# A change to a kernel

A Trainium2 kernel in raw Bass. Each change is traced through the code before it is run; then its result is given, and at the end why.

## The inputs

From the reference program:

~~~python
D_MODEL = 1024
BATCH = 1
SEQ = 1024
DEPTH = 1
DEC_BATCH = 8
DEC_SEQ = 4
PAST_LEN = 1024
PAGE_SIZE = 128
HEAD_DIM = 64
NSA_HEADS = 8
NSA_GROUPS = 2
NSA_HPG = NSA_HEADS // NSA_GROUPS
RET_HEADS = 4
RET_DK = 64
RET_DV = 64
MEM_HEADS = 4
N_MEM = 256
CMP_BLK = 32
CMP_STRIDE = 16
CMP_HID = 256
SLC_BLK = 64
N_SEL = 16
WINDOW = 512
Q_BLK = 128
RET_CHUNK = 128
N_EXPERTS = 32
TOP_K = 4
D_FF = 1024
SWIGLU_LIMIT = 7.0
SWIGLU_ALPHA = 1.702
MOE_BLK = 128
EPS = 1e-6
NEG = -1e30
BIG = 1e9
ROPE_BASE = 10000.0
SLC_RATIO = SLC_BLK // CMP_STRIDE
CMP_OVL = CMP_BLK // CMP_STRIDE - 1
NSA_Q_COLS = NSA_HEADS * HEAD_DIM
NSA_KV_COLS = 2 * NSA_GROUPS * HEAD_DIM
NSA_GATE_COLS = 3 * NSA_HEADS
RET_QK_COLS = RET_HEADS * RET_DK
RET_V_COLS = RET_HEADS * RET_DV
MEM_Q_COLS = MEM_HEADS * HEAD_DIM
SPLIT_SIZES = (NSA_Q_COLS, NSA_KV_COLS, NSA_KV_COLS, NSA_KV_COLS, NSA_GATE_COLS,
               RET_QK_COLS, RET_QK_COLS, RET_V_COLS, RET_V_COLS, MEM_Q_COLS)
~~~

The reference program's inputs, by name, type and shape:

~~~text
x_prompt: float32 [1, 1024, 1024]
x_sample: float32 [8, 4, 1024]
mem_prompt: float32 [1, 256, 1024]
cache_cmp_kv: float32 [1, 80, 128, 2, 2, 64]
cache_slc_kv: float32 [1, 80, 128, 2, 2, 64]
cache_win_kv: float32 [1, 8, 512, 2, 2, 64]
state_ret: float32 [1, 8, 4, 64, 64]
cache_mem_kv: float32 [1, 8, 256, 2, 4, 64]
page_table: int32 [8, 8]
norm1_g: float32 [1, 1024]
w_in: float32 [1, 1024, 2584]
q_norm_g: float32 [1, 64]
k_norm_cmp_g: float32 [1, 64]
k_norm_slc_g: float32 [1, 64]
k_norm_win_g: float32 [1, 64]
cmp_pe_k: float32 [1, 32, 64]
cmp_w1_k: float32 [1, 2048, 256]
cmp_w2_k: float32 [1, 256, 64]
cmp_pe_v: float32 [1, 32, 64]
cmp_w1_v: float32 [1, 2048, 256]
cmp_w2_v: float32 [1, 256, 64]
ret_norm_g: float32 [1, 64]
mem_norm_g: float32 [1, 1024]
w_mem_kv: float32 [1, 1024, 512]
mem_q_norm_g: float32 [1, 64]
mem_k_norm_g: float32 [1, 64]
w_out: float32 [1, 1024, 1024]
norm2_g: float32 [1, 1024]
w_router: float32 [1, 1024, 32]
b_router: float32 [1, 32]
w_up: float32 [1, 32, 1024, 2048]
b_up: float32 [1, 32, 2048]
w_down: float32 [1, 32, 1024, 1024]
b_down: float32 [1, 32, 1024]
~~~

## The kernel

This version passes the check below. Parts that the changes do not touch are left out, as marked.

~~~python
import concourse.bass as bass
from concourse import mybir
from contextlib import ExitStack
ALU = mybir.AluOpType
ACT = mybir.ActivationFunctionType
AX = mybir.AxisListType
F32 = mybir.dt.float32
BF16 = mybir.dt.bfloat16
I32 = mybir.dt.int32
P = 128
D = 1024
KC = D // P
S = 1024
PT = S // P
DB, QS = 8, 4
SR = DB * QS
T = S + SR
NT = PT + 1
HD = 64
G, HPG = 2, 4
NMEM = 256
MT = NMEM // P
IN = 2584
# ... lines 24 to 26 left out
NCMP = 63
HID = 256
PAGES, PAGE = 8, 128
POOL_PAGES = (1, 4, 7)
ACT_PAGES = (2, 5)
WIN = 512
NE, TOPK, FF = 32, 4, 1024
# ... lines 34 to 46 left out
def shape_tables():
# ... lines 48 to 79 left out
    for pair in range(2):
# ... lines 81 to 87 left out
    ds = np.zeros((P, 4, SR))
# ... lines 89 to 94 left out
    for half in range(2):
# ... lines 96 to 112 left out
    at, packed = {}, []
# ... lines 114 to 117 left out
    for names in (early, late + tuple(n for n in tab if n not in early + late)):
        cols, off = [], 0
# ... lines 120 to 123 left out
        packed.append(np.ascontiguousarray(np.concatenate(cols, 1)))
# ... lines 125 to 132 left out
    pass
def rows(t):
    return SR if t == PT else P
# ... lines 136 to 149 stand in the diff
    for jt in range(4):
        eng.dma_start(rows_of[:, jt].rearrange("p a (r d) -> p r a d", r=2)[:, r], prompt[:, jt, r]).then_inc(semaphore[0], 16)
def phase_project(nc, k):
    i, o, at, C = k.i, k.o, k.at, k.C
# ... lines 154 to 158 left out
    pg = lambda t: 4 * min(t, NT) + max(t - NT, 0)
    with ExitStack() as ctx:
        sb = lambda n, s, d=F32: ctx.enter_context(nc.sbuf_tensor(n, s, d))
        ps = lambda n, s, d=F32: ctx.enter_context(nc.psum_tensor(n, s, d))
        sem = k.sem
# ... lines 164 to 173 left out
        sTm = k.buT[:].rearrange("p (h n) -> p h n", h=4)
# ... lines 175 to 180 left out
        xT = [ps(f"xTp{j}", [P, 4, P]) for j in range(2)]
# ... lines 182 to 188 left out
        s_x = sem("x_loaded")
# ... lines 190 to 197 left out
        s_out = [sem(f"z_stored{j}") for j in range(2)]
        s_dc, s_g0 = sem("project_dve_chain"), sem("gains_ready")
        s_gr, s_gt = sem("gain_rows_loaded"), sem("gain_rows_turned")
# ... lines 201 to 210 left out
        def _(sp):
            def load_x(t):
                if t >= 1:
                    sp.wait_ge(s_xs, t)
                sp.dma_start(xb[:rows(t), :], xsrc(t)).then_inc(s_x, 16)
# ... lines 216 to 224 left out
            with nc.allow_non_contiguous_dma(reason="gain vectors, small"):
                sp.dma_start(gx[:, 1, :], i["mem_norm_g"].rearrange("l (c p) -> p (l c)", p=P)).then_inc(s_c, 16)
                for j, n in enumerate(("q_norm_g", "mem_q_norm_g")):
                    for half in range(2):
                        sp.dma_start(gq[64 * half:64 * half + 64, j:j + 1], i[n].rearrange("l d -> d l")).then_inc(s_c, 16)
            load_w(2)
            sp.dma_start(C[:, P:], i["tables_a"][:, P:]).then_inc(s_c, 16)
            for j, n in enumerate(("k_norm_slc_g", "k_norm_win_g", "mem_k_norm_g")):
                sp.dma_start(ghead[:, j, :], i[n].broadcast_to([P, HD])).then_inc(s_c, 16)
            sp.dma_start(k.tok[:], i["tokens"]).then_inc(s_c, 16)
            sp.dma_start(k.pages[:], i["page_table"].rearrange("(o b) p -> o (b p)", o=1)).then_inc(s_c, 16)
            for n in range(3, len(SL)):
                load_w(n)
            for t in range(NA):
                if t == 2:
                    with nc.allow_non_contiguous_dma(reason="position encodings and gain, small"):
                        for j, n in enumerate(("k", "v")):
                            sp.dma_start(k.pe_c[:, j, :], i[f"cmp_pe_{n}"][0].rearrange("(c r) d -> (r d) c", r=2)).then_inc(k.s_enc, 16)
                        for half in range(2):
                            sp.dma_start(k.gkc[64 * half:64 * half + 64, :], i["k_norm_cmp_g"].rearrange("l d -> d l")).then_inc(k.s_enc, 16)
# ... lines 245 to 249 left out
                if t == PT:
                    for j in range(2):
                        sp.wait_ge(s_out[j], stored(PT - 2 + j))
# ... lines 253 to 266 left out
                elif t == PT:
# ... lines 268 to 271 left out
                else:
                    if t == NT:
                        sp.wait_ge(s_o, PT)
                        sp.wait_ge(s_pt, pg(PT) + 4)
                        wk = i["cmp_w1_k"][0].rearrange("(c p) h -> p c h", p=P)
                        sp.dma_start(k.buT[:].rearrange("p (c h) -> p c h", h=HID), wk[:, 13:15]).then_inc(k.s_key_w, 16)
                        sp.dma_start(k.bdT[:].rearrange("p (c h) -> p c h", h=HID), wk[:, 15:16]).then_inc(k.s_key_w, 16)
# ... lines 279 to 285 stand in the diff
            for t in range(NA):
                R, zz = rows(t), z[t % 2]
# ... lines 288 to 297 left out
                if t == PT:
                    for j in range(2):
                        pool.wait_ge(s_out[j], stored(PT - 2 + j))
# ... lines 301 to 307 stand in the diff
            def pre(t):
                R = rows(t)
# ... lines 310 to 312 left out
                for c in range(KC):
                    mm = nc.tensor.transpose(xT[c // 4][:, c % 4, :R], xs[:R, c * P:(c + 1) * P], ident[:R, :R])
                mm.then_inc(s_xT, 1)
            def project(t):
                R = rows(t)
# ... lines 318 to 387 left out
            def retention_scores(t):
                pe.wait_ge(s_ptev, pg(t) + 4)
# ... lines 390 to 418 left out
            nc.tensor.transpose(oR[:, 0:KC], gain_rows, ident[:KC, :KC]).then_inc(s_gt, 1)
# ... lines 420 to 429 left out
        def _(act):
            def pre(t):
                R = rows(t)
                act.wait_ge(s_x, 16 * (t + 1))
# ... lines 434 to 438 left out
            def evict_z(t):
# ... lines 440 to 444 left out
                for n, (c0, cn) in enumerate(slices(t)):
                    s = zs(t) + n
                    act.wait_ge(s_zmm, s + 1)
                    if n == 0 and t >= 2:
                        act.wait_ge(s_out[t % 2], stored(t - 2))
# ... lines 450 to 452 left out
                        else:
                            act.wait_ge(s_pt, pg(t - 1))
                            act.wait_ge(s_rot, min(t - 1, NT))
                    nc.scalar.copy(zz[:R, c0:c0 + cn], zp[s % 2][:R, :cn]).then_inc(s_zev, 1)
# ... lines 457 to 463 left out
            def evict_sample():
# ... lines 465 to 468 left out
                act.wait_ge(s_out[t % 2], stored(t - 2))
                act.wait_ge(s_pool, t - 1)
                act.wait_ge(s_o, t - 1)
                for n in range(4):
                    nc.scalar.copy(zz[:SR, 512 * n:512 * n + 512], zp[0][32 * n:32 * n + 32, :]).then_inc(s_zev, 1)
# ... lines 474 to 480 left out
            def squares(t):
# ... lines 482 to 485 left out
                elif t >= 1:
                    act.wait_ge(s_pt, pg(t - 1) + (2 if t - 1 < NT else 1))
# ... lines 488 to 496 left out
            def evict_post(t, step):
# ... lines 498 to 500 left out
                if step == 2:
                    act.wait_ge(s_pt, g + 1)
                    if t >= NT:
                        nc.scalar.copy(k.mkT[:, :, (t - NT) * P:(t - NT + 1) * P], pt[g % 2][:, 0:2, :]).then_inc(s_ptev, 1)
# ... lines 505 to 511 left out
                if step == 3 and t < NT:
                    act.wait_ge(s_pt, g + 3)
                    nc.scalar.copy(k.rT[:, 0:4, :R], pt[g % 2][:, :, :R]).then_inc(s_ptev, 1)
                    act.wait_ge(s_pt, g + 4)
                    nc.scalar.copy(k.rT[:, 4:6, :R], pt[(g + 1) % 2][:, 0:2, :R]).then_inc(s_ptev, 1)
# ... lines 517 to 530 left out
        def _(dve):
            n_dc = [0]
            def link(ins):
                n_dc[0] += 1
                ins.then_inc(s_dc, 1)
                dve.wait_ge(s_dc, n_dc[0])
# ... lines 537 to 551 left out
            def norm(t):
# ... lines 553 to 556 left out
                nc.vector.tensor_scalar(hss[:R, 0, :], hss[:R, 0, :], 1.0 / HD, EPS, ALU.mult, ALU.add).then_inc(s_hms, 1)
# ... lines 558 to 578 left out
                if t >= 1:
                    dve.wait_ge(s_pt, pg(t))
# ... lines 581 to 594 left out
            def retention(t):
                dve.wait_ge(s_sT, t + 1)
                nc.vector.tensor_tensor(sTm, sTp[:], C[:, at["dmaskT"]].rearrange("p (h n) -> p h n", h=4), ALU.mult).then_inc(s_sTm, 1)
# ... lines 598 to 609 left out
            dve.wait_ge(s_gt, 1)
# ... lines 611 to 613 left out
            for t in range(NA):
                if t == 1:
                    dve.wait_ge(s_c, 16 * 11)
                    nc.vector.tensor_scalar(gq[:], gq[:], HD ** -0.5, None, ALU.mult).then_inc(s_g0, 1)
# ... lines 618 to 628 left out
def phase_compress(nc, k):
    i, o, at, C, B = k.i, k.o, k.at, k.C, k.B
    SEQ = [("T", 0, 0), ("T", 0, 1), ("M", 0, 0, 0), ("M", 0, 0, 1), ("M", 0, 1, 0), ("M", 0, 1, 1),
           ("M", 1, 0, 0), ("M", 1, 0, 1), ("S", 0, 0), ("S", 0, 1), ("M", 1, 1, 0), ("N", 0, 0), ("M", 1, 1, 1), ("S", 1, 0),
           ("M", 2, 0, 0), ("N", 1, 0), ("M", 2, 0, 1), ("S", 1, 1), ("M", 2, 1, 0), ("S", 2, 0), ("M", 2, 1, 1), ("N", 2, 0), ("S", 2, 1)]
    with ExitStack() as ctx:
# ... lines 635 to 659 stand in the diff
        raw, sq, rt = sb("kc_raw", [P, 252]), sb("kc_sq", [P, 252]), sb("kc_rt", [P, 252])
        tp = [ps(f"ctp{j}", [P, 4, P]) for j in range(3)]
        acc = [ps(f"cacc{j}", [P, 512]) for j in range(2)]
        ret_o = [t[:SR, 0, :].rearrange("p (i n) -> p i n", i=2) for t in tp[1:]]
        kcp, vcp, bp = ps("kcp", [P, 512]), ps("vcp", [P, 512]), ps("cbp", [P, 512])
        s_w = [k.s_key_w, sem("value_weights_loaded")]
        s_s, s_x, s_xo = sem("cmp_small_loaded"), k.s_pairs, k.s_pool_pairs
        s_xa = [None] + [sem(f"act_pairs_loaded{j}") for j in range(2)]
        s_t, s_te = sem("pairs_transposed"), [sem("pairs_evicted_dve"), sem("pairs_evicted_act")]
        s_b, s_be = sem("pe_bias_done"), sem("pe_bias_evicted")
        s_m, s_g = sem("hidden_done"), sem("gelu_done")
# ... lines 671 to 674 left out
        s_l, s_z, s_q, s_rs, s_rm, s_ro, s_rd = (sem("state_loaded"), sem("qxi_zeroed"), sem("qxi_spread"), sem("s_ret_scores"),
                                                 sem("s_ret_masked"), sem("s_ret_out"), sem("s_ret_delta"))
        s_sg, s_rms, s_rrt, s_st, s_out, s_gt = (sem("silu_sigmoid"), sem("ret_mean_square"), sem("ret_root"), sem("state_updated"),
                                           sem("state_stored"), sem("gates_ready_ret"))
# ... lines 679 to 695 stand in the diff
            sp.dma_start(B[:, 0:first_b], i["tables_b"][:, 0:first_b]).then_inc(s_tb, 16)
            for done, value in k.z_stored:
                sp.wait_ge(done, value)
# ... lines 699 to 719 stand in the diff
            for e in range(2):
                act.dma_start(k.value_w[e], wv[:, e:12:2]).then_inc(s_w[1], 16)
            for op, gi, kv, *half in SEQ:
                nb = SRC[gi][1]
                if op == "T":
                    act.wait_ge(s_t, 2 * kv + 2)
                    nc.scalar.copy(by_phase(xT[kv][:, 1, :]), in_order(tp[(2 * kv + 1) % 3])).then_inc(s_te[1], 1)
                if (op, gi, kv) == ("T", 0, 1):
                    for done, value in k.z_stored:
                        act.wait_ge(done, value)
# ... lines 730 to 751 stand in the diff
                    nc.scalar.activation(sq[:, :nn], raw[:, :nn], ACT.Square).then_inc(s_sq, 1)
                    act.wait_ge(s_ms, gi + 1)
                    nc.scalar.activation(rt[:, :nn], rt[:, :nn], ACT.Sqrt).then_inc(s_rt, 1)
# ... lines 755 to 759 left out
        def _(pe):
            ident = C[:, at["ident"]]
            def retention():
# ... lines 763 to 778 left out
                mm.then_inc(s_rd, 1)
# ... lines 780 to 784 left out
            for op, gi, kv, *half in SEQ:
                b0, nb = SRC[gi]
                if op == "T":
                    if kv == 0:
                        pe.wait_ge(s_x[0], 64)
                        pe.wait_ge(s_xo[0], 64)
# ... lines 791 to 798 left out
                if op == "M" and gi == 0:
                    hh = half[0]
# ... lines 801 to 813 left out
                    if n >= 2:
                        pe.wait_ge(s_g, n - 1)
                    for jj in range(16):
                        c0 = 64 * (jj % 8) + jj // 8
                        mm = nc.tensor.matmul(acc[n % 2][:, :126].rearrange("p (g n) -> p g n", n=NCMP),
                                              w1[kv][jj][:, hh * P:hh * P + P], xT[kv][:, :, c0:c0 + NCMP], start=(jj == 0), stop=(jj == 15))
                    mm.then_inc(s_m, 1)
                    if hh == 0:
# ... lines 822 to 826 left out
                    if kv == 1 and hh == 1:
                        retention()
# ... lines 829 to 859 stand in the diff
                            pe.wait_ge(s_kc, gi)
                        for g in range(G):
                            for hh in range(2):
                                mm = nc.tensor.matmul(kcp[64 * g:64 * g + 64, :nb * NCMP].rearrange("p (b n) -> p b n", n=NCMP),
                                                      w2[:, 0, hh, :], h4(hh)[:, g], start=(hh == 0), stop=(hh == 1))
                        mm.then_inc(s_k, 1)
                    else:
                        if gi >= 1:
                            pe.wait_ge(s_vc, gi)
                        for b in range(nb):
                            for g in range(G):
                                for hh in range(2):
                                    mm = nc.tensor.matmul(vcp[:NCMP, (b * G + g) * HD:(b * G + g + 1) * HD],
# ... lines 873 to 881 left out
        def _(dve):
            n_dc = [0]
            def link(ins):
                n_dc[0] += 1
                ins.then_inc(s_dc, 1)
                dve.wait_ge(s_dc, n_dc[0])
            parts = ((P, slice(0, PT), 0, 4 * PT), (SR, slice(PT, NT), 4 * PT, 4 * NT))
            def sample_operands():
# ... lines 890 to 895 left out
                for h in range(4):
                    last = nc.vector.tensor_tensor(vz[:, h], k.rvs[:, h * 64:h * 64 + 64].unsqueeze(1).broadcast_to([SR, DB, HD]),
                                                   bc(B[:SR, at["ofrow"]], HD), ALU.mult)
                last.then_inc(s_q, 1)
                dve.wait_ge(s_rs, 1)
                dm = B[:SR, at["dmaskTs"]].rearrange("p (i a n) -> p a i n", a=2, i=2)
                so = sTm[:].rearrange("p (i a) n -> p a i n", a=2)
                nc.vector.tensor_tensor(so[:, 0], ret_s[0][:], dm[:, 0], ALU.mult)
                nc.vector.tensor_tensor(so[:, 1], ret_s[1][:], dm[:, 1], ALU.mult).then_inc(s_rm, 1)
# ... lines 905 to 920 stand in the diff
                    last = nc.vector.tensor_copy(k.oret[:SR, PT, :].rearrange("p (i a e) -> p a i e", i=2, a=2)[:, a], ret_o[a][:])
                last.then_inc(s_rc, 1)
                dve.wait_ge(s_rd, 1)
                for m in range(2):
                    f = st[:, m].rearrange("p b e -> p (b e)")
                    last = nc.vector.scalar_tensor_tensor(out=f, in0=f, scalar=C[:, at["decay"]][:, 2 + m:3 + m], in1=ret_d[m][:],
                                                          op0=ALU.mult, op1=ALU.add)
                last.then_inc(s_st, 1)
            def mean_squares():
                for R, ts, a, b in parts:
# ... lines 931 to 933 left out
                    nc.vector.tensor_scalar(ms[:R, a:b], ms[:R, a:b], 1.0 / HD, EPS, ALU.mult, ALU.add).then_inc(s_rms, 1)
            def gates():
                dve.wait_ge(s_sg, 2)
                dve.wait_ge(s_gn, 16)
                for R, ts, a, b in parts:
                    hv = lambda x: x[:R, ts].rearrange("p t (h d) -> p (t h) d", d=64)
                    link(nc.vector.tensor_tensor(k.rg[:R, ts], k.rg[:R, ts], silu[:R, ts], ALU.mult))
                    last = nc.vector.tensor_tensor(hv(k.rg), hv(k.rg), gain[:R].unsqueeze(1).broadcast_to([R, b - a, HD]), ALU.mult)
                last.then_inc(s_gt, 1)
            def normalise():
                dve.wait_ge(s_rrt, 1)
                for R, ts, a, b in parts:
                    hv = lambda x: x[:R, ts].rearrange("p t (h d) -> p (t h) d", d=64)
                    link(nc.vector.reciprocal(ms[:R, a:b], ms[:R, a:b]))
                    link(nc.vector.tensor_tensor(hv(k.oret), hv(k.oret), bc(ms[:R, a:b], HD), ALU.mult))
                    link(nc.vector.tensor_tensor(k.oret[:R, ts], k.oret[:R, ts], k.rg[:R, ts], ALU.mult))
            nc.vector.memset(share[:], 1.0 / 32)
            for op, gi, kv, *half in SEQ:
                b0, nb = SRC[gi]
                nn = nb * NCMP
                if (op, gi, kv) == ("S", 0, 1):
                    mean_squares()
                if (op, gi, kv, half) == ("M", 2, 0, [1]):
# ... lines 957 to 964 stand in the diff
                    dve.wait_ge(s_b, 2 * kv + 2)
                    nc.vector.tensor_copy(bias[:, 2 * kv:2 * kv + 2], bp[:, HID * kv:HID * kv + 2]).then_inc(s_be, 1)
# ... lines 967 to 972 stand in the diff
                    dve.wait_ge(s_k, gi + 1)
                    nc.vector.tensor_copy(raw[:, :nn], kcp[:, :nn]).then_inc(s_raw, 1)
                if op == "S" and kv == 1:
                    dve.wait_ge(s_v, gi + 1)
                    nc.vector.tensor_copy(k.vc[:, b0:b0 + nb, :], vcp[:NCMP, :nb * P].rearrange("p (b x) -> p b x", b=nb)).then_inc(s_vc, 1)
                if op == "N":
# ... lines 979 to 982 left out
                    nc.vector.scalar_tensor_tensor(out=k.kcT[:, b0:b0 + nb, :].rearrange("p b n -> p (b n)"), in0=raw[:, :nn], scalar=gkc[:, 0:1],
                                                   in1=rt[:, :nn], op0=ALU.mult, op1=ALU.mult).then_inc(s_kc, 1)
def phase_prompt(nc, k):
    i, o, at, C, B = k.i, k.o, k.at, k.C, k.B
    wide = lambda x: UNITS[x][1] >= 4 and UNITS[x][0] in ("L", "W")
    win = lambda qt: list(range(max(0, qt - 4), qt + 1))
    UNITS = []
# ... lines 990 to 1021 left out
    with ExitStack() as ctx:
        sb = lambda n, s, d=F32: ctx.enter_context(nc.sbuf_tensor(n, s, d))
        ps = lambda n, s, d=F32: ctx.enter_context(nc.psum_tensor(n, s, d))
        sem = k.sem
# ... lines 1026 to 1038 left out
        s_m, s_sg = sem("masks_ready"), sem("gates_ready")
# ... lines 1040 to 1043 left out
        s_dc, s_out, s_z = sem("prompt_dve_chain"), sem("ret_state_stored"), sem("zero_ready")
# ... lines 1045 to 1050 left out
        def _(sp):
            for h in range(4):
                own = slice(64 * (h % 2), 64 * (h % 2) + 64)
                sp.dma_start(o["ret_p"][0, 0, h], k.Rbd[h // 2][own, own]).then_inc(s_out, 16)
            sp.dma_start(k.slot_dram.rearrange("e (r s) w -> (e r) (s w)", r=4), i["empty_slots"].rearrange("e (r s) w -> (e r) (s w)", r=4)).then_inc(s_out, 16)
            sp.wait_ge(s_z, 1)
            for rows_dram in (k.acc_dram, k.h_dram):
                sp.dma_start(rows_dram[T:T + PAD, :].rearrange("(b p) d -> p b d", p=PAD // 2),
                             zero[:PAD // 2].unsqueeze(1).broadcast_to([PAD // 2, 2, D])).then_inc(s_out, 16)
            load_caches(sp, k, False)
            sp.dma_start(o["win_s"].rearrange("l b s k g d -> (l b) s (k g d)")[:, :WIN - QS, :],
                         i["cache_win_kv"].rearrange("l b s k g d -> (l b) s (k g d)")[:, QS:, :]).then_inc(s_out, 16)
            sp.wait_ge(s_out, 16 * 7 + 16)
            sp.wait_ge(s_t, last_step[("M", PT - 1, 0)] + 1)
# ... lines 1065 to 1074 left out
        def _(pe):
            ident = C[:, at["ident"]]
            def scores(x):
# ... lines 1078 to 1094 left out
                else:
                    kT, first = (k.ksT, 0) if kind == "L" else (k.kwT, win(qt)[0])
# ... lines 1097 to 1242 left out
        def _(dve):
            n_dc = [0]
            def link(ins):
                n_dc[0] += 1
                ins.then_inc(s_dc, 1)
                dve.wait_ge(s_dc, n_dc[0])
# ... lines 1249 to 1328 left out
            for x in range(len(AT)):
                first = x < len(UNITS) and not wide(x) and not (x and wide(x - 1))
# ... lines 1331 to 1344 left out
def load_caches(eng, k, pool):
    for b in range(DB // 2):
        for pg in range(PAGES):
# ... lines 1348 to 1350 left out
            page = eng.value_load(k.pages[0:1, n:n + 1], min_val=0, max_val=k.i["cache_slc_kv"].shape[1] - 1)
# ... lines 1352 to 1367 left out
def phase_sample(nc, k):
    i, o, at, C, B = k.i, k.o, k.at, k.C, k.B
# ... lines 1370 to 1374 left out
    with ExitStack() as ctx:
        sb = lambda n, s, d=F32: ctx.enter_context(nc.sbuf_tensor(n, s, d))
        ps = lambda n, s, d=F32: ctx.enter_context(nc.psum_tensor(n, s, d))
        sem = k.sem
# ... lines 1379 to 1391 left out
        tp = [ps(f"stp{j}", [P, 4, P]) for j in range(3)]
# ... lines 1393 to 1403 left out
        def load_half(eng, c0, pages, loaded):
            for b in range(NB):
                for pg in pages:
                    n = (NB + b) * PAGES + pg
                    page = eng.value_load(k.pages[0:1, n:n + 1], min_val=0, max_val=i["cache_slc_kv"].shape[1] - 1)
# ... lines 1409 to 1640 left out
        def _(dve):
            n_dc = [0]
            def link(ins):
                n_dc[0] += 1
                ins.then_inc(s_dc, 1)
                dve.wait_ge(s_dc, n_dc[0])
# ... lines 1647 to 1673 left out
            def selected_maxima(st):
                nmk = B[:, at["newmask"]][:, st * SR:(st + 1) * SR]
                nc.vector.tensor_tensor(Pr[:, NS:WN], sN[:, 0:SR], nmk, ALU.add)
                for j in range(2):
# ... lines 1678 to 1687 left out
                    last = mx(nmh[:, j:j + 1], Pr[:, a:a + 512 + SR * j])
# ... lines 1689 to 1711 left out
            def mix(st):
                dve.wait_ge(s_ot, 1 if st == 0 else 3)
                for g in range(G):
# ... lines 1715 to 1717 left out
                    last = nc.vector.tensor_copy(dst, src)
# ... lines 1719 to 1747 left out
            for a in range(2):
                h = slice(64 * a, 64 * a + 64)
                for m in range(2):
                    for y in range(2):
                        c0 = (2 * y + m) * P
                        src = sW[h, c0:c0 + P].rearrange("p (x y h q) -> p x y h q", x=4, y=2, q=QS)[:, :, y, 2 * m + a]
                        last = nc.vector.tensor_copy(k.mixT[h, 6 + m, S:T].rearrange("p (x y q) -> p x y q", y=2, q=QS)[:, :, y], src)
# ... lines 1755 to 1765 left out
def phase_moe(nc, k):
    i, at, C, B = k.i, k.at, k.C, k.B
    with ExitStack() as ctx:
        sb = lambda n, s, d=F32: ctx.enter_context(nc.sbuf_tensor(n, s, d))
        ps = lambda n, s, d=F32: ctx.enter_context(nc.psum_tensor(n, s, d))
        sem = k.sem
# ... lines 1772 to 1788 left out
        hot, M = sb("onehot", [P, 2, TOPK, NE]), sb("chosen", [P, NT, NE])
        v8, i8, f8 = sb("top8", [P, 8]), sb("top8_at", [P, 8], mybir.dt.uint32), sb("top4_at", [P, TOPK])
        gd, gs = sb("gate_exp", [P, 2, TOPK]), sb("gate_sum", [P, 2])
        pair = sb("token_gate", [P, PT, TOPK, 2])
# ... lines 1793 to 1795 left out
        far, firstf, first = sb("first_far_behind", [P, NE]), sb("first_f", [P, 2]), sb("first_expert", [P, 1], I32)
# ... lines 1797 to 1814 left out
        ones_e, nb, inc, st, over, cap = (row(n) for n in range(6))
# ... lines 1816 to 1819 left out
        tp = [ps(f"etp{j}", [P, 4, P]) for j in range(2)]
# ... lines 1821 to 1824 left out
        s_w, s_g, s_x = k.s_w_out, sem("e_small_loaded"), k.s_x
# ... lines 1826 to 1831 left out
        s_m, s_rk, s_e, s_ge, s_d, s_sc = (sem("chosen_ready"), sem("ranks_done"), sem("gate_diff"), sem("gate_exp_done"),
# ... lines 1833 to 1840 left out
        s_i0, s_hs = sem("first_slots_loaded"), sem("sample_h_stored")
# ... lines 1842 to 1850 left out
        s_out, s_nat, s_fin = [sem(f"summed_loaded{t}") for t in range(NT)], sem("rows_in_order"), sem("outputs_stored")
# ... lines 1852 to 1858 left out
        half = lambda ap, n: ap.rearrange("p (b y x) -> p y b x", b=4, y=2)[:, n]
# ... lines 1860 to 1868 left out
        LAST = NE - 1
# ... lines 1870 to 1882 left out
        def need(eng, semaphore, value, absorb=False):
# ... lines 1884 to 1888 left out
        def overflow(eng, body, first=None, after=None):
# ... lines 1890 to 1912 left out
        def _(sp):
# ... lines 1914 to 1965 left out
            last = ordered_expert(sp, LAST)
# ... lines 1967 to 2135 left out
                nc.tensor.matmul(rk[:R, 0:NE], B[:, at["before"]][:, :R], M[:, t, :], start=False, stop=True).then_inc(s_rk, 1)
# ... lines 2137 to 2241 left out
        def _(act):
# ... lines 2243 to 2294 left out
            for j in range(TOPK):
                last = nc.scalar.activation(pair_s[SR * j:SR * j + SR, 1:2], gd[:SR, PT % 2, j:j + 1], ACT.Copy,
# ... lines 2297 to 2345 left out
        def _(dve):
# ... lines 2347 to 2349 left out
            def link(ins):
                n_dc[0] += 1
                ins.then_inc(s_dc, 1)
                dve.wait_ge(s_dc, n_dc[0])
# ... lines 2354 to 2377 left out
            def choose(t):
                R = rows(t)
                L = k.logits[:R, t % 2, :]
# ... lines 2381 to 2395 left out
            def destinations(t):
# ... lines 2397 to 2405 left out
                else:
                    with nc.allow_low_precision(reason="whole numbers, summed in float32"):
                        for j in range(TOPK):
                            last = V.tensor_reduce(dest_s[SR * j:SR * j + SR], hd[:SR, j, :], AX.X, ALU.add)
# ... lines 2410 to 2494 left out
            def prepare(n, e):
                if n >= 4:
                    dve.wait_ge(s_acc, 16 * added(n - 3))
                V.tensor_copy(idx_n[:, n % 4], idx[:, bass.ds(e * 8, 8)]).then_inc(s_ix, 1)
                V.tensor_copy(bu_n[:, n % 4], k.buT[:, bass.ds(e * 16, 16)]).then_inc(s_bu, 1)
# ... lines 2500 to 2569 left out
            def rows_in_order(loaded, which=ORDER):
                for t in which:
                    R = rows(t)
                    dve.wait_ge(s_out[t], loaded)
# ... lines 2574 to 2580 left out
            V.tensor_copy(bu_n[:, 0], k.buT[:, bass.ds(e0 * 16, 16)]).then_inc(s_bu, 1)
# ... lines 2582 to 2605 left out
            def block_body(b):
# ... lines 2607 to 2611 left out
                V.tensor_copy(bu_o[:], k.buT[:, bass.ds(e * 16, 16)]).then_inc(s_bu, 1)
# ... lines 2613 to 2618 left out
def program(nc, i, o, at):
    k = Ctx()
    k.i, k.o = i, o
    with ExitStack() as ctx:
        taken = []
        def sem(name):
            taken.append(nc.alloc_semaphore(name))
            return taken[-1]
# ... lines 2627 to 2630 left out
        k.sem = sem
        k.at = {n: slice(a, a + w) for n, (a, w) in at.items()}
# ... lines 2633 to 2635 left out
        sb = lambda n, s, d=F32: ctx.enter_context(nc.sbuf_tensor(n, s, d))
# ... lines 2637 to 2642 left out
        with ExitStack() as att:
# ... lines 2644 to 2657 left out
            k.pages = sb("pages", [1, DB * PAGES], I32)
            k.Rbd = [sb("ret_state0", [P, P])[:], shared[:, 8064:8192]]
            k.pe_c, k.gkc, k.s_enc = k.key[:].rearrange("p (j c) -> p j c", j=2), k.cnt[:, 0:1], sem("encodings_loaded")
            k.s_pairs = [sem(f"pairs_loaded{j}") for j in range(3)]
            k.s_pool_pairs = [sem(f"pool_pairs_loaded{j}") for j in range(3)]
            k.s_key_w, k.s_tables_b = sem("key_weights_loaded"), sem("tables_b_loaded")
            nB, nk, nv = i["tables_b"].shape[1], (DB + 1) * NCMP, (DB + 1) * P
            def kept(home):
                k.kept = home[:, 0:nB + nk + nv]
                k.B = home[:, 0:nB]
                k.kcT = home[:, nB:nB + nk].rearrange("p (b n) -> p b n", n=NCMP)
                k.vc = home[:NCMP, nB + nk:nB + nk + nv].rearrange("p (b x) -> p b x", x=P)
            with ExitStack() as early:
                k.w_in = early.enter_context(nc.sbuf_tensor("w_in", [P, KC, IN], F32))
# ... lines 2672 to 2679 stand in the diff
                phase_project(nc, k)
                phase_compress(nc, k)
            sb("kept_part_of_w_in", [P, nB + nk + nv])
            k.mixT = sb("mixT", [P, KC, T])
            recycle()
            with ExitStack() as dec:
                k.nat = dec.enter_context(nc.sbuf_tensor("cache_rows", [P, DB // 2, PAGES, 256], F32))
                k.natw = dec.enter_context(nc.sbuf_tensor("window_rows", [P, DB // 2, 4, 256], F32))
                k.s_cache, k.s_cache_pool = sem("caches_loaded"), sem("pool_caches_loaded")
                k.s_keys, k.s_vals = [sem(f"keys_loaded{b}") for b in range(DB // 2)], sem("values_loaded")
                k.s_keys_pool, k.s_vals_pool = [sem(f"pool_keys_loaded{b}") for b in range(DB // 2)], sem("pool_values_loaded")
# ... lines 2691 to 2698 left out
                k.s_x = [sem(f"xr_loaded{j}") for j in range(2)]
# ... lines 2700 to 2710 left out
_OUTS = [("xp", (1, S, D)), ("xs", (DB, QS, D)), ("cmp_p", (1, 1, S, 2, G, HD)), ("slc_p", (1, 1, S, 2, G, HD)),
         ("win_p", (1, 1, WIN, 2, G, HD)), ("ret_p", (1, 1, 4, HD, HD)), ("mem_p", (1, 1, NMEM, 2, 4, HD)),
         ("cmp_s", (1, DB, QS, 2, G, HD)), ("slc_s", (1, DB, QS, 2, G, HD)), ("win_s", (1, DB, WIN, 2, G, HD)),
         ("ret_s", (1, DB, 4, HD, HD))]
def kernel(**inputs):
    import numpy as _np
    import concourse.bacc as _bacc
    from concourse import mybir as _mybir
    from concourse.bass_utils import run_bass_kernel_spmd as _run
    nc = _bacc.Bacc("TRN2", target_bir_lowering=False, num_devices=1)
# ... lines 2721 to 2728 stand in the diff
    for n, a in given.items():
        arrays[f"in_{n}"] = a
# ... lines 2731 to 2736 left out
~~~

## The check

Each version is built for the chip and then run in the instruction-level simulator with its race detector on. The run must end, and the outputs must be finite and agree with the reference within bounds. A version can fail by a data race, a semaphore race, a deadlock, NaN or inf, wrong values, a read of memory that it has not written, or a refusal by the build. The simulator fills memory that was never written with NaN and refuses most reads of bytes that still belong to an earlier tile.

## Change 1, to the kernel above

~~~diff
--- before.py
+++ after.py
@@ -136,14 +136,16 @@
 def bc(ap, n):
     return ap.unsqueeze(2).broadcast_to([ap.shape[0], ap.shape[1], n])
 SRC = [(8, 1), (0, 4), (4, 4)]
+BOTH = slice(0, 2)
 SP_PAGES = [pg for pg in range(PAGES) if pg not in POOL_PAGES + ACT_PAGES]
-def load_pages(k, eng, gi, sequences, pages, semaphore):
+def load_pages(k, eng, gi, kv, sequences, pages, semaphore):
     for b in sequences:
         for pg in pages:
             n = (SRC[gi][0] + b) * PAGES + pg
             page = eng.value_load(k.pages[0:1, n:n + 1], min_val=0, max_val=k.i["cmp_pages"].shape[0] - 1)
-            src = k.i["cmp_pages"][bass.ds(page, 1)].rearrange("o p x -> (o p) x")
-            eng.dma_start(k.page_home[gi][b][:, pg], src).then_inc(semaphore[gi], 16)
+            src = k.i["cmp_pages"][bass.ds(page, 1)].rearrange("o p v x -> (o p) v x")
+            at = slice(128 * (PAGES * (b % 2) + pg), 128 * (PAGES * (b % 2) + pg) + 128)
+            eng.dma_start(k.page_home[:, kv, b // 2, at], src[:, kv]).then_inc(semaphore, 16)
 def load_prompt(k, eng, r, semaphore):
     prompt = k.o["cmp_p"].rearrange("l b (t m r) k g d -> (l b m) t r (k g) d", m=P, r=2)
     rows_of = k.hid.rearrange("p (t a x) -> p t a x", t=4, a=4)
@@ -279,7 +281,7 @@
                     sp.wait_ge(s_zev, zs(t + 1))
                     sp.dma_start(flat(o["mem_p"])[(t - NT) * P:(t - NT + 1) * P], zz[:, 0:512]).then_inc(so, 16)
                 if t >= PT:
-                    load_pages(k, sp, 1, ((0,), (), ())[t - PT], SP_PAGES, k.s_pairs)
+                    load_pages(k, sp, 1, BOTH, ((0,), (), ())[t - PT], SP_PAGES, k.s_pairs[1])
             k.z_stored = [(s_out[t % 2], stored(t)) for t in (NA - 2, NA - 1)]
         @block.gpsimd
         def _(pool):
@@ -301,7 +303,7 @@
                     pool.wait_ge(s_zmm, zs(NT))
                     load_prompt(k, pool, 1, k.s_pool_pairs)
                 if t >= PT:
-                    load_pages(k, pool, 1, ((0,), (), ())[t - PT], POOL_PAGES, k.s_pool_pairs)
+                    load_pages(k, pool, 1, BOTH, ((0,), (), ())[t - PT], POOL_PAGES, k.s_pool_pairs[1])
         @block.tensor
         def _(pe):
             ident = C[:, at["ident"]]
@@ -635,25 +637,26 @@
         sb = lambda n, s, d=F32: ctx.enter_context(nc.sbuf_tensor(n, s, d))
         ps = lambda n, s, d=F32: ctx.enter_context(nc.psum_tensor(n, s, d))
         sem = k.sem
-        second = sb("second_pages", [P, 4, 2048])
-        k.page_home[2] = [second[:, b].rearrange("p (q x) -> p q x", q=PAGES) for b in range(4)]
-        free = second[:].rearrange("p b x -> p (b x)")
-        xT = [free[:, 1024 * j:1024 * j + 1024].rearrange("p (g n) -> p g n", g=G) for j in range(2)]
+        second = sb("differences_sums", [P, 8192])
+        at_free = lambda off, n: second[:, off:off + n]
+        xT = [at_free(4096 + 1024 * j, 1024).rearrange("p (g n) -> p g n", g=G) for j in range(2)]
+        pairs_of = k.page_home.rearrange("p v s (q r e x) -> p v s q r e x", q=16, r=8, e=2)
+        after = [at_free(2048 * kv, 2048).rearrange("p (s q r x) -> p s q r x", s=2, q=16, r=8) for kv in range(2)]
+        wsum = [at_free(off, 2048).rearrange("p (r h) -> p r h", r=8) for off in (6144, 4096)]
+        middle = [sb(f"middle{j}", [P, 256]) for j in range(2)]
         rest_w = sb("weight_rest", [P, 4, HID])
         w1 = [[k.key_w[0][:, jj] for jj in range(8)] + [k.key_w[1][:, jj] for jj in range(5)] + [k.buT[:, 0:HID], k.buT[:, HID:2 * HID], k.bdT[:]],
               [k.value_w[jj % 2][:, jj // 2] for jj in range(12)] + [rest_w[:, jj] for jj in range(4)]]
         w2 = sb("w2", [P, 2, 2, HD])
         pe_c, gkc = k.pe_c, k.gkc
         bias = sb("cbias", [P, 4])
-        hid = k.hid[:, 0:2 * 2 * 504].rearrange("p (a b n) -> p a b n", a=2, b=2)
+        hid = k.hid.rearrange("p (a b n) -> p a b n", a=2, b=2)
         pairs = k.hid.rearrange("p (t a x) -> p t a x", t=4, a=4)
-        at_free = lambda off, n: free[:, off:off + n]
-        silu = at_free(2048, NT * 256).rearrange("p (t x) -> p t x", t=NT)
-        qx = at_free(4352, 512).rearrange("p (i b n) -> p i b n", i=2, b=DB)
-        sTm = at_free(4864, 4 * SR)[:SR].rearrange("p (h n) -> p h n", h=4)
-        vz = at_free(4992, 2048)[:SR].rearrange("p (h b d) -> p h b d", h=4, b=DB)
-        st = at_free(7040, 1024).rearrange("p (i b d) -> p i b d", i=2, b=DB)
-        columns = [ap.rearrange("p b (q v g r n) -> p v r b g q n", q=PAGES, v=2, g=G, r=8) for ap in (k.first_pages, second[:])]
+        silu = at_free(0, NT * 256).rearrange("p (t x) -> p t x", t=NT)
+        qx = at_free(2304, 512).rearrange("p (i b n) -> p i b n", i=2, b=DB)
+        sTm = at_free(2816, 4 * SR)[:SR].rearrange("p (h n) -> p h n", h=4)
+        st = at_free(2944, 1024).rearrange("p (i b d) -> p i b d", i=2, b=DB)
+        vz = at_free(6144, 2048)[:SR].rearrange("p (h b d) -> p h b d", h=4, b=DB)
         sq_r, ms, gain = sb("ret_sq", [P, 256]), sb("ret_ms", [P, NT * 4]), sb("ret_gain", [P, HD])
         share = sb("one_32nd", [P, 1])
         dram_state = lambda ap: ap[0].rearrange("b (i a) d e -> (a d) i b e", a=2)
@@ -679,17 +682,20 @@
         ret_d = [kcp, vcp]
         ret_s = [t[:SR, 0:2 * SR].rearrange("p (i n) -> p i n", i=2) for t in ret_d]
         s_bp, s_rc, s_tb, s_gn = sem("pe_bias_parts_copied"), sem("s_ret_out_copied"), sem("sample_tables_loaded"), sem("ret_gain_loaded")
-        s_h1, s_hc, s_hs = sem("first_half_done"), sem("first_half_copied"), sem("halves_summed")
+        s_mid, s_mc, s_hs = sem("middle_done"), sem("middle_copied"), sem("outputs_summed")
+        s_df, s_ws = sem("differences_ready"), sem("weight_sums_ready")
+        s_xv, s_xov, s_xav = sem("value_pages_loaded"), sem("pool_value_pages_loaded"), sem("act_value_pages_loaded")
         pass_of = {x[1:]: n for n, x in enumerate(x for x in SEQ if x[0] == "M")}
-        halves = [acc, tp[1:]]
+        outer = [(acc[n][:, 0:256], acc[n][:, 256:512]) for n in range(2)]
+        mid = [t[:].rearrange("p a b -> p (a b)")[:, 0:256] for t in (tp[0], tp[2])]
         by_phase = lambda ap: ap.rearrange("p (r n) -> p n r", r=8)
         in_order = lambda t: t[:].rearrange("p a b -> p (a b)").rearrange("p (n r) -> p n r", r=8)
         done_by = lambda n, e: (n + 1 - e) // 2
         block = ctx.enter_context(nc.Block())
-        def second_home_free(eng):
-            eng.wait_ge(s_m, 4)
-            eng.wait_ge(s_gt, 1)
-            eng.wait_ge(s_out, 32)
+        def load_second(eng, pages, semaphores):
+            for kv in range(2):
+                eng.wait_ge(s_m, pass_of[1, kv, 1] + 1)
+                load_pages(k, eng, 2, kv, range(4), pages, semaphores[kv])
         @block.sync
         def _(sp):
             first_b = at["dmaskTs"].stop
@@ -699,21 +705,20 @@
             sp.dma_start(gain[:], i["ret_norm_g"].broadcast_to([P, HD])).then_inc(s_gn, 16)
             for m in range(2):
                 sp.dma_start(st[:, m], dram_state(i["state_ret"])[:, m]).then_inc(s_l, 16)
-            load_pages(k, sp, 1, (1, 2, 3), SP_PAGES, s_x)
+            load_pages(k, sp, 1, BOTH, (1, 2, 3), SP_PAGES, s_x[1])
             sp.dma_start(B[:, first_b:], i["tables_b"][:, first_b:]).then_inc(k.s_tables_b, 16)
             for j, n in enumerate(("k", "v")):
                 sp.dma_start(w2[:, j], i[f"cmp_w2_{n}"][0].rearrange("(c p) d -> p c d", p=P)).then_inc(s_s, 16)
             sp.wait_ge(s_st, 1)
             for m in range(2):
                 sp.dma_start(dram_state(o["ret_s"])[:, m], st[:, m]).then_inc(s_out, 16)
-            second_home_free(sp)
-            load_pages(k, sp, 2, range(4), SP_PAGES, s_x)
+            load_second(sp, SP_PAGES, (s_x[2], s_xv))
+            sp.wait_ge(s_out, 32)
         @block.gpsimd
         def _(pool):
             nc.gpsimd.memset(qx[:], 0.0).then_inc(s_z, 1)
-            load_pages(k, pool, 1, (1, 2, 3), POOL_PAGES, s_xo)
-            second_home_free(pool)
-            load_pages(k, pool, 2, range(4), POOL_PAGES, s_xo)
+            load_pages(k, pool, 1, BOTH, (1, 2, 3), POOL_PAGES, s_xo[1])
+            load_second(pool, POOL_PAGES, (s_xo[2], s_xov))
         @block.scalar
         def _(act):
             wv = i["cmp_w1_v"][0].rearrange("(c p) h -> p c h", p=P)
@@ -730,22 +735,26 @@
                     act.dma_start(rest_w[:], wv[:, 12:16]).then_inc(s_w[1], 16)
                     for R, ts in ((P, slice(0, PT)), (SR, slice(PT, NT))):
                         nc.scalar.activation(silu[:R, ts], k.rg[:R, ts], ACT.Sigmoid).then_inc(s_sg, 1)
-                    load_pages(k, act, 1, range(4), ACT_PAGES, s_xa)
+                    load_pages(k, act, 1, BOTH, range(4), ACT_PAGES, s_xa[1])
                 if op == "M":
                     hh = half[0]
                     n = pass_of[gi, kv, hh]
-                    out = hid[:, kv, hh, :nb * 126]
+                    out = hid[:, kv, hh, :126 if gi == 0 else 512]
                     if gi == 0:
                         act.wait_ge(s_be, kv + 1)
                         act.wait_ge(s_m, n + 1)
-                        src = acc[n % 2][:, :nb * 126]
+                        src = acc[n % 2][:, :126]
                     else:
+                        act.wait_ge(s_mid, n - 3)
+                        if n >= 6:
+                            act.wait_ge(s_hs, n - 5)
+                        nc.scalar.copy(middle[n % 2][:], mid[n % 2]).then_inc(s_mc, 1)
                         act.wait_ge(s_hs, n - 3)
                         src = out
                     nc.scalar.activation(out, src, ACT.Gelu_apprx_tanh, bias=bias[:, 2 * kv + hh:2 * kv + hh + 1]).then_inc(s_g, 1)
-                    if (gi, kv, hh) == (0, 1, 1):
-                        second_home_free(act)
-                        load_pages(k, act, 2, range(4), ACT_PAGES, s_xa)
+                    if gi == 1 and hh == 1:
+                        act.wait_ge(s_m, n + 1)
+                        load_pages(k, act, 2, kv, range(4), ACT_PAGES, (s_xa[2], s_xav)[kv])
                 if op == "N":
                     nn = nb * NCMP
                     act.wait_ge(s_raw, gi + 1)
@@ -829,31 +838,38 @@
                 if op == "M" and gi:
                     hh = half[0]
                     n = pass_of[gi, kv, hh]
-                    if kv == 0 and hh == 0:
-                        pe.wait_ge(s_x[gi], 16 * nb * len(SP_PAGES))
-                        pe.wait_ge(s_xo[gi], 16 * nb * len(POOL_PAGES))
-                        pe.wait_ge(s_xa[gi], 16 * nb * len(ACT_PAGES))
                     if n == 4:
-                        pe.wait_ge(s_g, 4)
+                        pe.wait_ge(s_g, n - 1)
                     elif n == 5:
                         pe.wait_ge(s_rc, 1)
                     else:
                         pe.wait_ge(s_hs, n - 5)
-                    for jj in range(16):
-                        out = halves[n % 2][jj // 8]
-                        out = out[:].rearrange("p a b -> p (a b)") if n % 2 else out[:]
-                        out = out.rearrange("p (b g q n) -> p g b q n", b=nb, g=G, q=PAGES)
-                        for g in range(G):
-                            mm = nc.tensor.matmul(out[:, g], w1[kv][jj][:, hh * P:hh * P + P], columns[gi - 1][:, kv, jj % 8, :, g],
-                                                  start=jj % 8 == 0 and g == 0, stop=jj % 8 == 7 and g == G - 1)
-                        if jj == 7:
-                            mm.then_inc(s_h1, 1)
+                    if hh == 0:
+                        pe.wait_ge(s_df, 2 * gi + kv - 1)
+                    def products(out, weights, columns):
+                        for r in range(8):
+                            mm = nc.tensor.matmul(out.rearrange("p (s q x) -> p s q x", s=2, q=16), weights[r], columns[:, :, :, r],
+                                                  start=r == 0, stop=r == 7)
+                        return mm
+                    def middle_products():
+                        if gi == 1 and hh == 0:
+                            pe.wait_ge(s_ws, kv + 1)
+                        products(mid[n % 2], [wsum[kv][:, r, hh * P:hh * P + P] for r in range(8)],
+                                 pairs_of[:, kv, :, :, :, 1]).then_inc(s_mid, 1)
+                    block_of = lambda first: [w1[kv][first + r][:, hh * P:hh * P + P] for r in range(8)]
+                    if n != 4:
+                        middle_products()
+                    products(outer[n % 2][0], block_of(0), pairs_of[:, kv, :, :, :, 0])
+                    mm = products(outer[n % 2][1], block_of(8), after[kv])
                     mm.then_inc(s_m, 1)
+                    if n == 4:
+                        middle_products()
                 if op == "S":
                     pe.wait_ge(s_g, pass_of[gi, kv, 1] + 1)
                     if gi == 0 and kv == 0:
                         pe.wait_ge(s_s, 16 * 2)
-                    h4 = lambda hh: hid[:, kv, hh, :nb * 126].rearrange("p (b g n) -> p g b n", g=G, n=NCMP)
+                    h4 = lambda hh: (hid[:, kv, hh, :126].rearrange("p (b g n) -> p g b n", g=G, n=NCMP) if gi == 0 else
+                                     hid[:, kv, hh, :].rearrange("p (b n g) -> p g b n", g=G, n=64)[:, :, :, 0:NCMP])
                     if kv == 0:
                         pe.wait_ge(s_st, 1)
                         if gi >= 1:
@@ -905,16 +921,44 @@
             def turned(kv):
                 dve.wait_ge(s_t, 2 * kv + 1)
                 nc.vector.tensor_copy(by_phase(xT[kv][:, 0, :]), in_order(tp[(2 * kv) % 3])).then_inc(s_te[0], 1)
-            def sum_of_halves(gi, kv, hh):
+            def differences(gi, kv):
+                if gi == 1 and kv == 1:
+                    dve.wait_ge(s_out, 32)
+                if gi == 1 and kv == 0:
+                    dve.wait_ge(s_x[1], 64 * len(SP_PAGES))
+                    dve.wait_ge(s_xo[1], 64 * len(POOL_PAGES))
+                    dve.wait_ge(s_xa[1], 64 * len(ACT_PAGES))
+                if gi == 2:
+                    dve.wait_ge((s_x[2], s_xv)[kv], 64 * len(SP_PAGES))
+                    dve.wait_ge((s_xo[2], s_xov)[kv], 64 * len(POOL_PAGES))
+                    dve.wait_ge((s_xa[2], s_xav)[kv], 64 * len(ACT_PAGES))
+                    dve.wait_ge(s_m, pass_of[1, kv, 1] + 1)
+                for s in range(2):
+                    even, odd, nxt = pairs_of[:, kv, s, :, :, 0], pairs_of[:, kv, s, :, :, 1], after[kv][:, s]
+                    if gi == 1:
+                        nc.vector.memset(nxt[:, 15, :, 6:8], 0.0)
+                    nc.vector.tensor_tensor(nxt[:, :, :, 0:6], even[:, :, :, 2:8], odd[:, :, :, 0:6], ALU.subtract)
+                    last = nc.vector.tensor_tensor(nxt[:, 0:15, :, 6:8], even[:, 1:16, :, 0:2], odd[:, 0:15, :, 6:8], ALU.subtract)
+                link(last)
+                for s in range(2):
+                    even, odd = pairs_of[:, kv, s, :, :, 0], pairs_of[:, kv, s, :, :, 1]
+                    last = nc.vector.tensor_tensor(even, even, odd, ALU.subtract)
+                last.then_inc(s_df, 1)
+            def weight_sums(kv):
+                if kv == 0:
+                    dve.wait_ge(s_rd, 1)
+                for r in range(8):
+                    last = nc.vector.tensor_tensor(wsum[kv][:, r], w1[kv][r], w1[kv][8 + r], ALU.add)
+                last.then_inc(s_ws, 1)
+            def outputs(gi, kv, hh):
                 n = pass_of[gi, kv, hh]
-                first, next_ = ((t[:].rearrange("p a b -> p (a b)") if n % 2 else t[:]).rearrange("p (x n) -> p x n", n=64) for t in halves[n % 2])
-                out = hid[:, kv, hh, :].rearrange("p (x n) -> p x n", n=NCMP)
+                out = hid[:, kv, hh, :].rearrange("p (x e g) -> p x e g", e=2, g=G)
+                pair = lambda ap: ap.rearrange("p (x g) -> p x g", g=G)
                 dve.wait_ge((s_k, s_v)[kv], gi)
-                dve.wait_ge(s_h1, n - 3)
-                nc.vector.tensor_copy(out, first[:, :, 0:NCMP]).then_inc(s_hc, 1)
+                dve.wait_ge(s_mc, n - 3)
                 dve.wait_ge(s_m, n + 1)
-                dve.wait_ge(s_hc, n - 3)
-                nc.vector.tensor_tensor(out, next_[:, :, 1:64], out, ALU.add).then_inc(s_hs, 1)
+                nc.vector.tensor_tensor(out[:, :, 0], pair(outer[n % 2][0]), pair(middle[n % 2][:]), ALU.add)
+                nc.vector.tensor_tensor(out[:, :, 1], pair(outer[n % 2][1]), pair(middle[n % 2][:]), ALU.add).then_inc(s_hs, 1)
             def sample_state():
                 dve.wait_ge(s_ro, 1)
                 for a in range(2):
@@ -957,8 +1001,17 @@
                     normalise()
                 if op == "T":
                     turned(kv)
+                if (op, gi, kv, half) == ("M", 1, 0, [0]):
+                    weight_sums(0)
+                    weight_sums(1)
                 if op == "M" and gi:
-                    sum_of_halves(gi, kv, half[0])
+                    outputs(gi, kv, half[0])
+                if (op, gi, kv, half) == ("M", 1, 0, [1]):
+                    differences(1, 1)
+                if (op, gi, kv, half) == ("M", 1, 1, [1]):
+                    differences(2, 0)
+                if (op, gi, kv, half) == ("M", 2, 0, [1]):
+                    differences(2, 1)
                 if op == "M" and gi == 0 and half[0] == 0:
                     dve.wait_ge(s_b, 2 * kv + 1)
                     nc.vector.tensor_copy(sq_r[:], bp[:, HID * kv:HID * kv + HID]).then_inc(s_bp, 1)
@@ -967,6 +1020,8 @@
                     if kv == 0:
                         sample_operands()
                         gates()
+                    else:
+                        differences(1, 0)
                 if (op, gi, kv, half) == ("M", 0, 1, [1]):
                     sample_state()
                 if op == "S" and kv == 0:
@@ -2672,8 +2727,7 @@
                 strip = lambda c: k.w_in[:, c, 512:2560]
                 by_row = lambda ap: ap.rearrange("p (c h) -> p c h", h=HID)
                 k.hid = strip(2)
-                k.first_pages = k.w_in[:, 3:7, 512:2560]
-                k.page_home = [None, [strip(3 + b).rearrange("p (q x) -> p q x", q=PAGES) for b in range(4)], None]
+                k.page_home = k.w_in[:, 3:7, 512:2560].rearrange("p (v s) x -> p v s x", v=2)
                 k.key_w = [by_row(strip(7)), by_row(k.w_in[:, 1, 1280:2560])]
                 k.value_w = [k.w_in[:, 2:8, 256 * e:256 * e + 256] for e in range(2)]
                 kept(k.w_in[:].rearrange("p c n -> p (c n)"))
@@ -2721,8 +2775,8 @@
     (tables_a, tables_b), at, tokens, slots = shape_tables()
     arrays, i, o = {}, {}, {}
     given = {n: _np.ascontiguousarray(inputs[n]) for n in _INS}
-    rows = given.pop("cache_cmp_kv")[0].reshape(-1, 8, 8, 2, 2, G, HD)
-    given["cmp_pages"] = _np.ascontiguousarray(rows.transpose(0, 3, 6, 4, 5, 2, 1)).reshape(-1, P, 256)
+    rows = given.pop("cache_cmp_kv")[0].reshape(-1, 4, 2, 8, 2, 2, G, HD)
+    given["cmp_pages"] = _np.ascontiguousarray(rows.transpose(0, 4, 7, 5, 3, 2, 1, 6)).reshape(-1, P, 2, P)
     given["tables_a"], given["tables_b"] = tables_a, tables_b
     given["tokens"] = tokens
     given["empty_slots"] = slots
~~~

### Trace

1. Hunks, in order.
 - `load_pages` takes `kv` and one semaphore, and writes `k.page_home[:, kv, b // 2, at]`.
 - Project SP and Pool load sequence 0, both kv, on `s_pairs[1]` and `s_pool_pairs[1]`.
 - Compress buffers: `second` [P, 8192] holds `after`, `wsum`, `xT`, `silu`, `qx`, `sTm`, `st` and `vz`; `middle` is new.
 - New semaphores `s_mid`, `s_mc`, `s_df`, `s_ws` and three value-page ones; PSUM views `outer` (acc) and `mid` (tp[0], tp[2]).
 - SP, Pool and ACT use `load_second`, or its ACT form.
 - ACT copies the middle from PSUM, then applies the gelu.
 - PE does three products of eight matmuls per pass.
 - DVE gains `differences`, `weight_sums` and `outputs`, and calls them.
 - `page_home` is strips 3 to 6; the host layout of `cmp_pages` changes.

2. Is the algebra right? Output e=0 is W0·even + W1·odd = W0(even−odd) + (W0+W1)odd. Output e=1 is W0·odd + W1·next = W1(next−odd) + (W0+W1)odd. `outer[0]` uses `block_of(0)` on the in-place difference, `outer[1]` uses `block_of(8)` on `after`, and the middle uses `wsum` on slot e=1. The signs agree.

3. Layout. The host splits 128 tokens as 4·2·8·2 (q4, e, r, parity). The transpose gives page, parity·d, v, r, e, q4, g: [P, 2, 128]. In `page_home` a page takes 128 columns, and `(q r e x)` = 16·8·2·8 = 2048. For x 0 to 5, next is `even[..., 2:8]`; for x 6 to 7 it is the next page's x 0 to 1. Page 7 of the first sequence borrows from the second, but that is block 63, which `[:, :, :, 0:NCMP]` drops. Page 15 is zeroed at gi = 1, and no gi = 2 write covers it. `outputs` writes (x e g), so n = 2·q4+e within a page, as `h4` reads it. This closes.

4. Project-phase destination. Sequence 0 now writes strips 3 and 5, where it wrote only strip 3. Both are columns 512:2560 of w_in chunks. The Pool wait `pool.wait_ge(s_zmm, zs(NT))` covers every chunk through tile PT. SP's own wait at t = PT is in left-out lines and is not judged.

5. Counts and contents of `differences`. SP_PAGES is [0, 3, 6]. Gi 1 increments `s_x[1]` by 16·3 in project and 16·9 here, total 192 = 64·3; Pool gives 192, ACT 128. For gi 2 each kv gets the same on its own semaphore. `even = even − odd` follows `link(last)`, so the reads for `after` are over. PE waits `s_df` at 1, 2, 3, 4, which matches the call order (1,0), (1,1), (2,0), (2,1).

6. Overlays. `after[0]` is 0..2048 over `silu`; DVE's `gates` read of it was linked at kv = 0, before `differences(1, 0)`. `after[1]` is 2048..4096 over the silu tail, `qx`, `sTm` and `st`. The PE reads precede `s_rd`, and the state stores close with `dve.wait_ge(s_out, 32)`. `wsum[0]` lies on `vz` and `wsum[1]` on `xT`; both follow `dve.wait_ge(s_rd, 1)`, incremented by PE after all gi = 0 passes. The TensorE page of the Trainium skill says matmuls start and end in program order, so that increment covers the earlier reads.

7. Reloading `page_home` for gi 2. Pass numbers are 0 to 3 for gi 0, 4 to 7 for gi 1 and 8 to 11 for gi 2. kv = 0 waits `s_m` ≥ 6, and kv = 1 waits 8. Pass 4's late middle precedes pass 5's increment, and pass 5's own middle comes first. Both DVE and PE accesses are therefore before the reload.

8. PSUM reuse, pass by pass. `outer[n % 2]` is acc[n % 2]; previously passes 4, 6 and so on held both acc banks.
 - Pass 4 writes acc[0]. Last reader: the gelu of pass 2. Wait: `pe.wait_ge(s_g, n - 1)` = 3. Closed. Its middle writes tp[0], whose transposes were evicted before the gi = 0 passes using `xT`, and `s_ws` comes later still.
 - Pass 5 writes acc[1] and tp[2]. tp[2] carried `ret_o`, and `pe.wait_ge(s_rc, 1)` closes it. acc[1] was last read by the gelu of pass 3: `src = acc[n % 2][:, :126]` with n = 3, which raises `s_g` to 4.
 - Passes 6 and on wait `s_hs` ≥ n − 5, after both the DVE and ACT reads of the same pair.

9. Which line orders pass 5 behind gelu 3? The removed line was `pe.wait_ge(s_g, 4)` at pass 4. Now pass 4 asks for 3 and pass 5 asks only for `s_rc`. Pass 5 has hh = 1, so neither `s_df` nor `s_ws` is waited there.
 - Indirect path by `s_rc`: DVE increments it in `sample_state`, after `s_ro` from PE's `retention()`. No printed line makes that wait for the pass 3 gelu.
 - By pass 4's `s_df` ≥ 1: `differences(1, 0)` runs in DVE's pass 2 step and needs page loads and `s_b`. ACT issued its loads at T, before gelu 3.
 - By pass 4's `s_ws` ≥ 1: `weight_sums` runs after `s_rd`, a PE increment. DVE waits on ACT's `s_mc` only in `outputs`, after the `s_ws` increments.
 - By a PE wait between passes 4 and 5: SEQ has none. ("S", 0, 1), which asks `s_g` ≥ 4, comes after pass 5.
 The gelu needs pass 3's `s_m`, so only code after that pass could supply the order. The body of `retention()` is partly left out; its printed role and the removed explicit wait give no support for a hidden `s_g` wait.

10. Consequence. ACT's read of acc[1] in pass 3 and PE's pass 5 `start` write of the same bank and partitions are unordered. ACT would ordinarily finish early, so values would probably be right, but nothing enforces it. The PSUM page of the Trainium skill says a TensorE write beside a ScalarE read in one bank and quadrant is a collision.

11. Remaining places. Deadlock: `outputs(1, 0, 0)` needs `s_k` ≥ 1 from ("S", 0, 0), which PE reaches after pass 5 without needing `s_hs`. Pass 6 needs `s_hs` 1 and `s_df` 2, and both follow from `s_k` 1, `s_mc` 2 and `s_m` 6. `differences(2, 0)` needs kv = 0 loads released at `s_m` 6, and `differences(2, 1)` needs those at 8; both are reached.

12. Operands. `outputs` adds one PSUM and one SBUF input, within the single PSUM tensor input of VectorE. Each product writes 256 fp32 columns. The second `start` in a bank clears only written-bits, and the first group has already ended. `middle` adds 2 KiB; the space total cannot be formed.

13. Weighing. The only open place is acc[1] between gelu 3 and pass 5. It is an ordering fault that a race detector should report even where timing is kind; no certain value or build fault competes with it. The forecast is a data race on that PSUM bank, with the left-out part of `retention()` as the main doubt.

Verdict before the run: it fails with a data race (chance of passing: 13 in 100).

### Result

The version failed with a data race.

~~~text
PsumBankConflict: PSUM bank conflict (core 0): PE WRITE(cacc1) and the earlier Activation READ(cacc1) both use PSUM bank 4, partitions 0-31, and nothing orders them: the earlier instruction is Activation instruction #208 and engine PE is only synchronized with Activation instructions through #207.
Prior Instruction I-3238 : ACT Activation wait:S[hidden_done]>=4 out=[dt.float32@w_in_set+7216:[[20672, 128], [1, 126]]] in=[dt.float32@cacc1_set:[[512, 128], [1, 126]], dt.float32@cbias_set+3:[[4, 128], [1, 1]], 1, 0] func=ActivationFunctionType.Gelu_apprx_tanh  update:S[gelu_done]++1
Current Instruction I-3754 :  PE Matmult out=[dt.float32@cacc1_set:[[512, 128], [1, 256]]] in=[dt.float32@w_in_set+8264:[[20672, 128], [2584, 2], [128, 16], [1, 8]], dt.float32@w_in_set+18728:[[20672, 128], [1, 128]]] start_tensor_calc=True stop_tensor_calc=False tile_size=(128, 128) tile_position=(0, 0) 
~~~

## Trying a fix

Step 9 found this fault. Activation #208 is the pass 3 gelu, waiting `hidden_done` >= 4 and reading `cacc1`; PE's `start` matmul of pass 5 writes it while synchronised only through #207. Pass 5 itself must wait for `s_g` 4, leaving pass 4's shorter wait.

~~~diff
--- before.py
+++ after.py
@@ -842,4 +842,5 @@
                         pe.wait_ge(s_g, n - 1)
                     elif n == 5:
+                        pe.wait_ge(s_g, n - 1)
                         pe.wait_ge(s_rc, 1)
                     else:
~~~

Pass 5 now asks for `s_g` 4, which the pass 3 gelu supplies, before writing `acc[1]`. That gelu needs only `s_m` 4 and `s_be` 2 and precedes ACT's copy for pass 4, so no cycle appears. Later passes wait for `s_hs`, which follows both readers of their bank pair. No count or allocation changes. The remaining risk is a fault beyond pass 5, in the `gi == 2` reloads or the value layout, hidden by the early stop. Chance of passing: 86 in 100.

The patched version passed the check.

The run confirms that the patched version passes the whole check, though it was not run on a chip. The patch cures the fault: pass 5 cannot write `acc[1]` before gelu 3 has read it. It gives up one small overlap, because the wait also stands before pass 5's `middle_products()`, which writes tp[2] and needs no gelu. Asking for `s_g` 4 at pass 4 again would also order the two accesses, but it would take back pass 4's shorter wait.

## Why change 1 failed

The PSUM page of the Trainium skill decides the case: two engines may not access one bank in the same partitions at the same time, so a wait must order them. Before the change, pass 4 wrote both acc banks behind `pe.wait_ge(s_g, 4)`, and pass 5 wrote `tp[1]` and `tp[2]` instead. The change gives `acc[1]` to pass 5 but lowers pass 4's wait to 3 and adds no wait for gelu 3 at pass 5. On a chip nothing arbitrates: an overlap raises `PSUM_COLLISION` and the read can return wrong data.

The trace in hindsight. The forecast was right, and by the right cause. Step 9 decided it: it asked what orders pass 5 behind gelu 3 and ruled out `s_rc`, `s_df` and `s_ws` one by one; step 10 named the bank conflict. Step 9 rested on the partly left-out body of `retention()`, as it said itself, and the message settles that doubt. Step 4 left SP's wait at t = PT unjudged. The patched version keeps everything else in the change, so the check raised nothing against steps 2 to 7 and 11, and no second fault showed.

To carry over. When a change splits one pass's accumulators over different PSUM banks, list for each pass the last reader of every bank it now writes, and check that a wait at or before that pass reaches that reader's count; where a wait is lowered because a bank moved to a later pass, the order it gave must hold before that later pass writes the bank, by a wait there or by another chain of waits.
